# A change to a kernel

A Trainium2 kernel in raw Bass. Each change is traced through the code before it is run; then its result is given, and at the end why.

## The inputs

From the reference program:

~~~python
D_MODEL = 1024
BATCH = 1
SEQ = 512
DEPTH = 2
DEC_BATCH = 8
DEC_SEQ = 1
PAST_LEN = 2048
PAGE_SIZE = 128
N_A_LAYERS = DEPTH // 2
N_B_LAYERS = DEPTH - N_A_LAYERS
D_FF = 2816
HG_HEADS = 8
HG_DK = D_MODEL // HG_HEADS
HG_DV = D_MODEL // HG_HEADS
HG_CHUNK = 64
MLA_HEADS = 8
QK_NOPE = 128
QK_ROPE = 64
V_HEAD = 128
KV_RANK = 256
Q_RANK = 384
ROPE_THETA = 10000.0
Q_BLOCK = 128
EPS = 1e-6
SM_SCALE = (QK_NOPE + QK_ROPE) ** -0.5
kernel_name = 'hgrn2_mla_yoco_macaron_step'
_drawn_inputs = setup_inputs
def setup_inputs(seed: int = 0) -> dict:
    key = jax.random.key(seed)
    ks = iter(jax.random.split(key, 40))
    D = D_MODEL
    n_pages = PAST_LEN // PAGE_SIZE
    n_pool = (DEC_BATCH * n_pages * 5) // 4
    def nrm(shape, scale):
        return scale * jax.random.normal(next(ks), shape, jnp.float32)
    def gain(shape):
        return 1.0 + nrm(shape, 0.02)
    page_table = jax.random.permutation(next(ks), n_pool)[: DEC_BATCH * n_pages]
    page_table = page_table.reshape(DEC_BATCH, n_pages).astype(jnp.int32)
    return {
        'x_prompt': nrm((BATCH, SEQ, D), 1.0),
        'x_sample': nrm((DEC_BATCH, DEC_SEQ, D), 1.0),
        'c_prompt': nrm((BATCH, D), 1.0),
        'c_sample': nrm((DEC_BATCH, D), 1.0),
        'state_hgrn': nrm((N_A_LAYERS, DEC_BATCH, HG_HEADS, HG_DK, HG_DV), 0.5),
        'cache_ckv': nrm((n_pool, PAGE_SIZE, KV_RANK), 1.0),
        'cache_krope': nrm((n_pool, PAGE_SIZE, QK_ROPE), 1.0),
        'page_table': page_table,
        'w_ada': nrm((DEPTH, D, 9 * D), 0.5 * D ** -0.5),
        'b_ada': nrm((DEPTH, 9 * D), 0.02),
        'g_norm': gain((DEPTH, 3, D)),
        'w_ffn_gu': nrm((DEPTH, 2, D, 2 * D_FF), D ** -0.5),
        'w_ffn_down': nrm((DEPTH, 2, D_FF, D), D_FF ** -0.5),
        'hg_w_in': nrm((N_A_LAYERS, D, 4 * D), D ** -0.5),
        'hg_lb': nrm((N_A_LAYERS + 1, D), 0.5),
        'hg_g_out': gain((N_A_LAYERS, D)),
        'hg_w_out': nrm((N_A_LAYERS, D, D), D ** -0.5),
        'kv_w_ada': nrm((D, 2 * D), 0.5 * D ** -0.5),
        'kv_b_ada': nrm((2 * D,), 0.02),
        'kv_g_norm': gain((D,)),
        'kv_w_down': nrm((D, KV_RANK + QK_ROPE), D ** -0.5),
        'kv_g_latent': gain((KV_RANK,)),
        'kv_w_uk': nrm((KV_RANK, MLA_HEADS, QK_NOPE), KV_RANK ** -0.5),
        'kv_w_uv': nrm((KV_RANK, MLA_HEADS, V_HEAD), KV_RANK ** -0.5),
        'q_w_down': nrm((N_B_LAYERS, D, Q_RANK), D ** -0.5),
        'q_g_norm': gain((N_B_LAYERS, Q_RANK)),
        'q_w_up': nrm((N_B_LAYERS, Q_RANK, MLA_HEADS, QK_NOPE + QK_ROPE), Q_RANK ** -0.5),
        'attn_w_out': nrm((N_B_LAYERS, MLA_HEADS * V_HEAD, D), (MLA_HEADS * V_HEAD) ** -0.5),
        'g_final': gain((D,)),
    }
def setup_inputs(seed=0):
    import zlib
    import numpy as np
    out = dict(_drawn_inputs(seed))
    spreads = {}
    factors = {'cache_ckv': 5.157,
     'cache_krope': 8.0,
     'g_norm': 3.114,
     'hg_g_out': 8.0,
     'kv_g_norm': 8.438,
     'kv_g_latent': 8.012,
     'q_g_norm': 8.0,
     'g_final': 2.732,
     'kv_b_ada': 2.759}
    for name, (base, spread) in spreads.items():
        noise = np.random.default_rng([zlib.crc32(name.encode()), seed]).standard_normal(out[name].shape)
        drawn = base * np.exp(spread * noise) if base else spread * noise
        out[name] = __import__('jax').numpy.asarray(drawn.astype(out[name].dtype))
    for name, factor in factors.items():
        out[name] = (out[name] * factor).astype(out[name].dtype)
    return out
~~~

## The kernel

This version passes the check below. Parts that the changes do not touch are left out, as marked.

~~~python
from contextlib import ExitStack, contextmanager
import concourse.bass as bass
from concourse import mybir
F32 = mybir.dt.float32
F32R = mybir.dt.float32r
U32 = mybir.dt.uint32
I32 = mybir.dt.int32
ALU = mybir.AluOpType
ACT = mybir.ActivationFunctionType
AX_X = mybir.AxisListType.X
P = 128
D = 1024
KD = D // P
NP = 512
NS = 8
NT = NP + NS
HT = NT // 2
DFF = 2816
MF = DFF // P
MFA = 12
MFB = MF - MFA
H = 8
KV = 256
RK = KV // P
RQ = 384
QK = RQ // P
ROPE = 64
PAST = 2048
PAGE = 128
NPG = PAST // PAGE
SEQS = 1 + NS
EPS = 1e-6
SM_SCALE = (P + ROPE) ** -0.5
RAW = 4
AHEAD = 2
SLOT = 2048
LAND = 64
ADA_W = 256
ADA_L = 9 * D // ADA_W
C_L0, C_KV, C_L1 = 0, 72, 88
NMOD = 160
V_NORM, V_FINAL, V_KVN, V_LAT, V_Q, V_HG, V_LB = 0, 48, 56, 64, 66, 69, 77
NVEC = 93
NEG = -3.0e38
K_ID, K_ROT, K_CAUS, K_COMB, K_NEW, K_END = 0, 128, 256, 384, 400, 464
ADA_FIRST = 14
ADA_FFN = MF
ADA_TAIL = ADA_L - ADA_FFN - H
def _stream():
    def ffn(with_ada):
        out = []
        for mn in (MFA, MFB):
            out += [SLOT] * (mn * (2 if with_ada else 1)) + [mn // 2 * 256] * 8
        return out
    return ([SLOT] * ADA_FIRST + ffn(True) + [SLOT] * (4 * H + ADA_TAIL + 4) + ffn(True) + [SLOT, KD * P] + ffn(False)
            + [SLOT, KD * P] + [QK * 384, RK * 256, RK * 256] * 4 + [RK * D] + [SLOT] * 4 + ffn(False))
STREAM = _stream()
SLOTS = len(STREAM)
class Tally:
    def __init__(self):
        self.n, self.per, self.i = {}, {}, None
    def add(self, key, by=1):
        self.n[key] = self.n.get(key, 0) + by
    def at(self, key, extra=0, times=1):
        v = self.n.get(key, 0) * times + extra
        if self.i is not None and self.per.get(key, 0):
            return self.i * (self.per[key] * times) + v
        return v
    def words(self, k):
        passes = range(self.count if self.i is not None else 1)
        assert len({STREAM[k + n * self.per.get("split", 0)] for n in passes}) == 1, k
        return STREAM[k]
    @contextmanager
    def loop(self, eng, count, per):
        before = dict(self.n)
        with eng.Fori(0, count) as i:
            self.i, self.per, self.count = i, per, count
            yield i
        self.i = None
        for k in list(self.n):
            step = self.n[k] - before.get(k, 0)
            assert step == per.get(k, 0), (k, step, per.get(k, 0))
            self.n[k] = before.get(k, 0) + count * step
        self.per = {}
def hgrn_events(project):
    t = (lambda a, n: [("tiles", a, n)]) if project else (lambda a, n: [])
    ada = (lambda j: [("ada", j, 0)]) if project else (lambda j: [])
    comb = (lambda j: [("comb", j, 0)]) if project else (lambda j: [])
    g = lambda kind, j=0: [(kind, j, 0)]
    return (g("vt") + t(0, 3) + g("level", 0) + t(3, 3) + g("level", 1) + t(6, 3) + g("level", 2) + t(9, 3)
            + g("level", 3) + t(12, 2) + g("outer", 0) + t(14, 2) + ada(0) + g("level", 4) + t(16, 2) + comb(0)
            + g("level", 5) + t(18, 2) + g("outer", 1) + t(20, 2) + g("level", 6) + t(22, 2) + g("level", 7)
            + t(24, 2) + g("kt") + t(26, 2) + g("state") + t(28, 2) + g("out") + t(30, 2) + ada(1)
            + g("outs") + comb(1))
def last_events():
    events, out, h = hgrn_events(False), [], 0
    for e in events:
        out.append(e)
        if e[0] in ("level", "outer") and h < H - 1:
            out.append(("norm", h, 0))
            h += 1
    return out + [("norm", n, 0) for n in range(h, H + 1)]
def project_events():
    return [("fresh", 0, 16), ("ada", 0, 0), ("tiles", 16, 8), ("comb", 0, 0), ("tiles", 24, 8), ("ada", 1, 0),
            ("comb", 1, 0)]
def build(nc, a, y_prompt, y_sample, st_prompt, st_sample, ckv_prompt, kr_prompt, ckv_sample, kr_sample):
    ctx = ExitStack()
    with ctx:
        at = [(nc.sbuf_base + 63) // 64 * 64]
        def place(name, shape, dt=F32, where=None):
            words = 1
            for s in shape[1:]:
                words *= s
            off = at[0] if where is None else where
            if where is None:
                at[0] += (4 * words + 63) // 64 * 64
            return nc.alloc_sbuf_tensor_at(name, list(shape), dt, offset=off)
        def group(first, *parts):
            out, off = [], first
            for name, shape, dt in parts:
                words = 1
                for s in shape[1:]:
                    words *= s
                out.append(place(name, shape, dt, off))
                off += (4 * words + 63) // 64 * 64
            return out, off
        def sem(name):
            return ctx.enter_context(nc.semaphore(name))
# ... lines 129 to 131 left out
        raw = [place(f"raw{r}", [P, SLOT]) for r in range(RAW)]
        w_lo = [place(f"w_lo{r}", [P, SLOT], F32R, at[0] - 4 * SLOT * (RAW - r)) for r in range(RAW)]
        w_hi = place("w_hi", [P, RAW, SLOT], F32R)
# ... lines 135 to 191 left out
        (qc_hi, qc_lo, qn, qrz, qr, kn, vh, ukt), e8 = group(
            pages_end, ("qc_hi", [P, QK, NT], F32R), ("qc_lo", [P, QK, NT], F32R),
            ("qn", [P, 2, NT], F32), ("qrz", [P, NT], F32), ("qr", [P, 2, NT], F32), ("kn", [P, 2, NP], F32),
            ("vh", [P, 4, 2 * P], F32), ("ukt", [P, 2, RK, P], F32))
# ... lines 196 to 211 left out
        ps = ctx.enter_context(nc.psum_tensor("ps", [P, 8, 512], F32))
        pair = [ps[:, 2 * b:2 * b + 2, 0:HT] for b in range(3)]
        def two(ap):
            return ap.rearrange("p (h n) -> p h n", h=2)
# ... lines 216 to 221 left out
        split_done = sem("lo_half_written")
# ... lines 223 to 245 left out
        gate_read = sem("gate_chunk_read")
        up_read = sem("up_chunk_read")
        hid_done = sem("hidden_chunk_split")
        res_done = sem("residual_chunk_multiplied")
        x_upd = sem("x_chunk_updated")
# ... lines 251 to 324 left out
        def _(sp):
            T = Tally()
            def slot(loads):
                k = T.n.get("slot", 0)
                r = k % RAW
                if k >= RAW:
                    sp.wait_ge(slot_used, T.at("slot", 1 - RAW))
                for dst, src in loads(raw[r][:]):
                    sp.dma_start(dst, src).then_inc(landed[r], LAND // len(loads(raw[r][:])))
                T.add("slot")
            def columns(view, col, width, k0=0, kn=KD):
                h = (kn + 1) // 2
                def loads(w):
                    d = w[:, 0:kn * width].rearrange("p (k n) -> p k n", k=kn)
                    return [(d[:, 0:h, :], view[:, k0:k0 + h, bass.ds(col, width)]),
                            (d[:, h:kn, :], view[:, k0 + h:k0 + kn, bass.ds(col, width)])]
                return slot(loads)
            def gate_up(view, m):
                def loads(w):
                    d = w.rearrange("p (k g n) -> p k g n", k=KD, g=2)
                    return [(d[:, :, g, :], view[:, :, g, bass.ds(m * P, P)]) for g in range(2)]
                return slot(loads)
            def ada_run(view, first, n):
                for j in range(min(4, n)):
                    columns(view, (first + j) * ADA_W, ADA_W)
                full = max(0, n - 4) // 4
                if full:
                    with T.loop(sp, full, {"slot": 4}) as i:
                        for j in range(4):
                            columns(view, i * (4 * ADA_W) + (first + 4 + j) * ADA_W, ADA_W)
                for j in range(4 + 4 * full, n):
                    columns(view, (first + j) * ADA_W, ADA_W)
            def ffn(l, j, ada=None):
                for m0, mn, kn in ((0, MFA, MFA // 2), (MFA, MFB, MFB // 2)):
                    if ada is not None:
                        view, first = ada
                        with T.loop(sp, mn // 2, {"slot": 4}) as i:
                            for q in range(2):
                                gate_up(gu_v[l, j], i * 2 + (m0 + q))
                                columns(view, i * (2 * ADA_W) + (first + m0 + q) * ADA_W, ADA_W)
                    else:
                        with T.loop(sp, mn // 4, {"slot": 4}) as i:
                            for q in range(4):
                                gate_up(gu_v[l, j], i * 4 + (m0 + q))
                        for q in range(mn // 4 * 4, mn):
                            gate_up(gu_v[l, j], m0 + q)
                    with T.loop(sp, 2, {"slot": 4}) as i:
                        for q in range(2):
                            for s in range(2):
                                columns(dn_v[l, j], i * 512 + q * 256, 256, m0 + s * kn, kn)
            def hgrn_project(h):
                def loads(w, g0=0):
                    d = w.rearrange("p (k g n) -> p k g n", k=KD, g=2)
                    return [(d[:, :, g, :], hg_v[:, :, g0 + g, bass.ds(h * P, P)]) for g in range(2)]
                slot(loads)
                columns(kvada_v, h * ADA_W, ADA_W)
                slot(lambda w: loads(w, 2))
                columns(ada_v[1], h * ADA_W, ADA_W)
# ... lines 383 to 401 left out
                def loads(w, hp=hp):
                    d = w[:, 0:QK * 384].rearrange("p (k n) -> p k n", k=QK)
                    out = []
                    for s in range(2):
                        out.append((d[:, :, s * P:(s + 1) * P], qu_v[:, :, 2 * hp + s, 0:P]))
                        out.append((d[:, :, 256 + s * ROPE:256 + (s + 1) * ROPE], qu_v[:, :, 2 * hp + s, P:P + ROPE]))
                    return out
# ... lines 409 to 414 left out
            def pages(seq, q):
                sp.wait_ge(pages_used, T.at("seq", 1))
                for p in range(NPG):
                    v = sp.value_load(pt_sb[0:1, bass.ds(seq * NPG + p, 1)], min_val=0, max_val=top)
                    sp.dma_start(pg[q][:, p, :], ckv_pages[:, bass.ds(v, 1), :].rearrange("p a r -> p (a r)")
                                 ).then_inc(pages_in[q][2 * p // NPG], 16)
                    sp.dma_start(pgk[q][:, p, :], kr_pages[:, bass.ds(v, 1), :].rearrange("p a r -> p (a r)")
                                 ).then_inc(pages_in[q][2 * p // NPG], 16)
                T.add("seq")
# ... lines 424 to 438 left out
        def _(pool):
            T = Tally()
# ... lines 441 to 462 left out
            def head_in(h, q):
                pool.dma_start(ss[:, q, :, :], st_in_v[bass.ds(h, 1)].rearrange("a k b v -> k (a b) v")
                               ).then_inc(ss_in[q], 16)
# ... lines 466 to 508 left out
        def _(pe):
            T = Tally()
            def split():
                pe.wait_ge(split_done, T.at("slot", 1))
            def slabs(kn, width):
                b = T.n.get("slot", 0) % RAW
                return (w_hi[:, b, 0:kn * width].rearrange("p (k n) -> p k n", k=kn),
                        w_lo[b][:, 0:kn * width].rearrange("p (k n) -> p k n", k=kn))
            def tile(out, wh, wl, xh, xl, start, stop):
                for t in range(2):
                    c = slice(t * HT, (t + 1) * HT)
                    pe.matmul(out[:, t, :], wh, xh[:, c], start=start, stop=False)
                    pe.matmul(out[:, t, :], wh, xl[:, c], start=False, stop=False)
                    mm = pe.matmul(out[:, t, :], wl, xh[:, c], start=False, stop=stop)
                return mm
            def chunk(out, hi, lo, col, xh, xl, kn, fresh=False):
                for k in range(kn):
                    if fresh:
                        pe.wait_ge(hn_done, T.at("hn", k + 1))
                    mm = tile(out, hi[:, k, col:col + P], lo[:, k, col:col + P], xh[:, k, :], xl[:, k, :],
                              k == 0, k == kn - 1)
                return mm
            def ada():
                hi, lo = slabs(KD, ADA_W)
                if T.n.get("ada", 0) or T.i is not None:
                    pe.wait_ge(rows_copied, T.at("ada"))
                split()
                for k in range(KD):
                    pe.matmul(ps[0:18, 6, 0:ADA_W], sc18[:, k, :], hi[:, k, :], start=(k == 0), stop=False)
                    mm = pe.matmul(ps[0:18, 6, 0:ADA_W], sc18[:, k, :], lo[:, k, :], start=False, stop=(k == 7))
                mm.then_inc(slot_used, 1)
                T.add("slot")
                T.add("ada")
            def ada_comb():
                pe.wait_ge(rows_copied, T.at("ada"))
                if T.n.get("comb", 0) or T.i is not None:
                    pe.wait_ge(mods_added, T.at("comb"))
                for j in range(2):
                    mm = pe.matmul(ps[:, 7, j * SEQS:(j + 1) * SEQS], rows[:, j * P:(j + 1) * P], comb,
                                   start=True, stop=True)
                mm.then_inc(comb_done, 1)
                T.add("comb")
# ... lines 551 to 558 left out
                            ada()
                            ada_comb()
                for j in range(4 + 4 * full, n):
                    ada()
                    ada_comb()
            def sum_squares(n, out=2):
                for c in range(n):
                    pe.wait_ge(sq_done, T.at("sq", c + 1))
                    for t in range(2):
                        mm = pe.matmul(pair[out][:, t, :], ones[:], sq[:, c % 2, t * HT:(t + 1) * HT],
                                       start=(c == 0), stop=(c == n - 1))
                    mm.then_inc(stats_done, 1)
                T.add("sq", n)
                T.add("root")
            def x_squares():
                pe.wait_ge(xsq_added, T.at("xn", KD, KD))
                for t in range(2):
                    mm = pe.matmul(pair[2][:, t, :], ones[:], rstd[:, t * HT:(t + 1) * HT], start=True, stop=True)
                mm.then_inc(x_stats, 1)
                T.add("xn")
            def fresh_pair(hi, lo):
                for k in range(KD):
                    pe.wait_ge(hn_done, T.at("hn", k + 1))
                    ends = []
                    for m in range(2):
                        c = slice(m * P, (m + 1) * P)
                        ends.append(tile(pair[m], hi[:, k, c], lo[:, k, c], hn_hi[:, k, :], hn_lo[:, k, :], k == 0,
                                         k == KD - 1))
                T.add("hn", KD)
                return ends
            def hidden(fresh=False, combine=False):
                hi, lo = slabs(KD, 2 * P)
                split()
                pe.wait_ge(gate_read, T.at("up", 1))
                if fresh:
                    pe.wait_ge(up_read, T.at("up", 1))
                    gate_end, up_end = fresh_pair(hi, lo)
                    gate_end.then_inc(gate_done, 1)
                    up_end.then_inc(slot_used, 1)
                    T.add("up")
                    T.add("slot")
                    return
                chunk(pair[0], hi, lo, 0, hn_hi, hn_lo, KD).then_inc(gate_done, 1)
                if combine:
                    ada_comb()
                pe.wait_ge(up_read, T.at("up", 1))
                chunk(pair[1], hi, lo, P, hn_hi, hn_lo, KD).then_inc(slot_used, 1)
                T.add("up")
                T.add("slot")
            def down(kn):
                with T.loop(pe, 2, {"slot": 4, "res": 4}):
                    for q in range(2):
                        for s in range(2):
                            hi, lo = slabs(kn, 256)
                            split()
                            for m in range(2):
                                if s == 0:
                                    pe.wait_ge(x_upd, T.at("res", m + 1))
                                for k in range(kn):
                                    c = slice(m * P, (m + 1) * P)
                                    mm = tile(pair[m], hi[:, k, c], lo[:, k, c], hid_hi[:, s * kn + k, :],
                                              hid_lo[:, s * kn + k, :], s == 0 and k == 0, s == 1 and k == kn - 1)
                                if s == 1 and m == 0:
                                    mm.then_inc(res_done, 1)
                            mm.then_inc(slot_used, 1)
                            T.add("slot")
                        T.add("res", 2)
            def ffn(with_ada):
                for half, mn in ((0, MFA), (1, MFB)):
                    pe.wait_ge(x_upd, T.at("res", 2))
                    by_hand = 2 if with_ada else mn % 4 or 4
                    for m in range(by_hand):
                        hidden(half == 0 and m == 0, with_ada and (half or m))
                        if with_ada:
                            ada()
                    if with_ada:
                        with T.loop(pe, (mn - 2) // 2, {"slot": 4, "up": 2, "ada": 2, "comb": 2}):
                            for q in range(2):
                                hidden(False, True)
                                ada()
                    else:
                        with T.loop(pe, (mn - by_hand) // 4, {"slot": 4, "up": 4}):
                            for q in range(4):
                                hidden()
                    T.add("hid", mn)
                    pe.wait_ge(hid_done, T.at("hid"))
                    down(mn // 2)
                if with_ada:
                    ada_comb()
            def out_projection(fresh):
                for s in range(4):
                    hi, lo = slabs(KD, 256)
                    split()
                    if fresh and s == 0:
                        pe.wait_ge(x_upd, T.at("res", 2))
                        ends = fresh_pair(hi, lo)
                    for m in range(2):
                        if fresh and s == 0:
                            mm = ends[m]
                        else:
                            pe.wait_ge(x_upd, T.at("res", m + 1))
                            mm = chunk(pair[m], hi, lo, m * P, hn_hi, hn_lo, KD)
                        mm.then_inc(slot_used if m else res_done, 1)
                    T.add("slot")
                    T.add("res", 2)
            def hgrn_step(events, q, first):
                def att():
                    b = T.n.get("att", 0) % 2
                    pe.wait_ge(att_read[b], T.at(f"att{b}", 1))
                    T.add("att")
                    T.add(f"att{b}")
                    return ps[:, 4 + b, :], att_done[b]
                for kind, j, n in events:
                    if kind == "fresh":
                        split()
                        i_end, f_end = fresh_pair(*slabs(KD, 2 * P))
                        i_end.then_inc(proj_mid, 1)
                        f_end.then_inc(slot_used, 1)
                        T.add("slot")
                    elif kind == "tiles":
                        for idx in range(j, j + n):
                            c, k = divmod(idx, KD)
                            hi, lo = slabs(KD, 2 * P)
                            if k == 0:
                                if c == 0:
                                    split()
                                    if not first:
                                        pe.wait_ge(i_read, T.at("proj"))
                                elif c == 1:
                                    if not first:
                                        pe.wait_ge(g_read, T.at("proj"))
                                elif c == 2:
                                    split()
                                    pe.wait_ge(q_read, T.at("proj", 1))
                                else:
# ... lines 694 to 717 left out
                    elif kind == "level":
# ... lines 719 to 721 left out
                        for c in range(4):
                            s = slice(c * P, (c + 1) * P)
                            mm = pe.matmul(out[:, s], kk[:, q, s], qs[:, q, s], start=True, stop=True)
                        mm.then_inc(done, 1)
# ... lines 726 to 745 left out
                    elif kind == "out":
                        out, done = att()
                        for c in range(4):
                            s = slice(c * P, (c + 1) * P)
                            if c == 1:
                                pe.wait_ge(st_done, T.at("head", 1))
# ... lines 752 to 951 left out
            def turn(g, q):
                b = 4 * (g % 2)
                pe.wait_ge(ct_copied_a, T.at("ct", g + 1))
                pe.wait_ge(ct_copied_d, T.at("ct", g + 1))
                for p in range(4):
                    for r in range(RK):
                        pe.transpose(ps[:, b + r, p * P:(p + 1) * P], pg[q][:, 4 * g + p, r * P:(r + 1) * P], ident)
                    mm = pe.transpose(ps[0:ROPE, b + 2, p * P:(p + 1) * P], pgk[q][:, 4 * g + p, :], ident)
                mm.then_inc(ct_t, 1)
            def scores(g, q):
                pe.wait_ge(ct_copied_a, T.at("ct", g + 3))
                pe.wait_ge(ct_copied_d, T.at("ct", g + 3))
                if g >= 2:
                    pe.wait_ge(sc_copied, T.at("ct", g - 1))
                o = ps[0:H, 3 + 4 * (g % 2), :]
                for r in range(RK):
                    pe.matmul(o, qsamp[:, q, r, :], cts[g % 2][:, r, :], start=(r == 0), stop=False)
                pe.matmul(o, qsamp[0:ROPE, q, 2, :], cts[g % 2][0:ROPE, 2, :], start=False, stop=True
                          ).then_inc(sc_mul, 1)
            def first_turns(q):
                pe.wait_ge(pages_in[q][0], T.at(f"seq{q}", 16 * NPG, 16 * NPG))
                T.add(f"seq{q}")
                turn(0, q)
                turn(1, q)
# ... lines 976 to 1045 left out
        def _(act):
            T = Tally()
            def split_hi():
                k = T.n.get("split", 0)
                if k == SLOTS:
                    return
                r = k % RAW
                turns = LAND * (k // RAW + 1)
                if T.i is not None:
                    turns = T.i * (LAND * T.per["split"] // RAW) + turns
                act.wait_ge(landed[r], turns)
                n = T.words(k)
                act.activation(w_hi[:, r, 0:n], raw[r][:, 0:n], ACT.Copy).then_inc(hi_done, 1)
                T.add("split")
            def ada():
                split_hi()
                act.wait_ge(slot_used, T.at("slot", 1))
                if T.n.get("ada", 0):
                    act.wait_ge(comb_done, T.at("ada"))
                act.activation(rows[:], ps[0:2 * SEQS, 6, 0:ADA_W], ACT.Copy).then_inc(rows_copied, 1)
                T.add("slot")
                T.add("ada")
            def ada_run(n):
                for j in range(min(4, n)):
                    ada()
                full = max(0, n - 4) // 4
                if full:
                    with T.loop(act, full, {"slot": 4, "split": 4, "ada": 4}):
                        for j in range(4):
                            ada()
                for j in range(4 + 4 * full, n):
                    ada()
            def squares(n, source):
                for c in range(n):
                    src = source(c)
                    if T.n.get("sq", 0) + c >= 2:
                        act.wait_ge(stats_done, T.at("sq", c - 1))
                    act.activation(sq[:, c % 2, :], src, ACT.Square).then_inc(sq_done, 1)
                T.add("sq", n)
            def take_root(n, out=2):
                act.wait_ge(stats_done, T.at("sq"))
                act.activation(two(root[:]), pair[out], ACT.Sqrt, scale=1.0 / (n * P), bias=eps[:, 0:1]
                               ).then_inc(root_done, 1)
            def x_square(c, wait=None):
                if wait is not None:
                    act.wait_ge(*wait)
                if T.n.get("xn", 0) or c >= 2:
                    act.wait_ge(xsq_added, T.at("xn", c - 1, KD))
                act.activation(sq[:, c % 2, :], x[:, c, :], ACT.Square).then_inc(xsq_done, 1)
            def updated(c):
                return x_upd, T.at("res", 3 + c)
            def x_root_of():
                act.wait_ge(x_stats, T.at("xn", 1))
                act.activation(two(root[:]), pair[2], ACT.Sqrt, scale=1.0 / D, bias=eps[:, 0:1]).then_inc(x_root, 1)
                T.add("xn")
            def norm(base, fresh=True):
                if fresh:
                    x_root_of()
                for c in range(KD):
                    act.wait_ge(tn_done, T.at("hn", c + 1))
                    if c >= 2:
                        act.wait_ge(hn_done, T.at("hnd", c - 1))
                    mod = dict(scale=amod[:, c, 0:1], bias=mods[:, base + c, 0:1])
                    act.activation(tt[:, c % 2, 0:NP], tn[:, c % 2, 0:NP], ACT.Identity, **mod)
                    act.activation(hn_hi[:, c, 0:NP], tn[:, c % 2, 0:NP], ACT.Identity, **mod).then_inc(aff_done, 1)
                T.add("hn", KD)
                T.add("hnd", KD)
            def hidden():
                split_hi()
                act.wait_ge(gate_done, T.at("up", 1))
                if T.n.get("up", 0) >= 2:
                    act.wait_ge(up_read, T.at("up"))
                act.activation(two(sg[:, T.n.get("up", 0) % 2, :]), pair[0], ACT.Silu).then_inc(gate_read, 1)
                T.add("up")
                T.add("slot")
            def ffn(with_ada):
                for half, mn in ((0, MFA), (1, MFB)):
                    by_hand = 2 if with_ada else mn
                    for m in range(by_hand):
                        hidden()
                        if with_ada:
                            ada()
                    if with_ada:
                        with T.loop(act, (mn - 4) // 2, {"slot": 4, "split": 4, "up": 2, "ada": 2}):
                            for q in range(2):
                                hidden()
                                ada()
                        for m in range(2):
                            hidden()
                            ada()
                    for c in range(KD):
                        split_hi()
                        T.add("slot")
                        if half and c % 2:
                            x_square(c - 1, updated(c - 1))
                            x_square(c, updated(c))
                    T.add("res", KD)
            def out_projection():
                for c in range(0, KD, 2):
                    split_hi()
                    T.add("slot")
                    x_square(c, updated(c))
                    x_square(c + 1, updated(c + 1))
                T.add("res", KD)
            def hgrn_step(events, q, h):
                def att():
                    b = T.n.get("att", 0) % 2
                    T.add("att")
                    T.add(f"att{b}")
                    return ps[:, 4 + b, :], att_done[b], T.at(f"att{b}"), att_read[b]
# ... lines 1156 to 1302 left out
            def att():
                b = T.n.get("att", 0) % 2
                T.add("att")
                T.add(f"att{b}")
                return ps[:, 4 + b, :], att_done[b], T.at(f"att{b}"), att_read[b]
            for hp in range(4):
# ... lines 1309 to 1321 left out
                act.wait_ge(q_done, 4 * hp + 4)
                act.activation(kn[:], ps[:, 0:2, :], ACT.Copy).then_inc(q_copied, 1)
                src, done, count, read = att()
                act.wait_ge(done, count)
# ... lines 1326 to 1351 left out
            def copy_pages(g):
                b = 4 * (g % 2)
                act.wait_ge(ct_t, T.at("ct", g + 1))
                act.activation(cts[g % 2][:, 0:2, :], ps[:, b:b + 2, :], ACT.Copy).then_inc(ct_copied_a, 1)
            def copy_scores(g):
                act.wait_ge(sc_mul, T.at("ct", g + 1))
                act.activation(srow[:, g * 512:(g + 1) * 512], ps[0:H, 3 + 4 * (g % 2), :], ACT.Copy
                               ).then_inc(sc_copied, 1)
# ... lines 1360 to 1374 left out
                if more:
                    copy_pages(0)
                    copy_pages(1)
            copy_pages(0)
            copy_pages(1)
            with T.loop(act, NS // 2 - 1, per):
                sequence(True)
                sequence(True)
            sequence(True)
            sequence(False)
            T.add("slot")
            out_projection()
            norm(C_L1 + 48)
            ffn(False)
            x_root_of()
            for w in range(10):
                t, half = divmod(w, 2)
                act.wait_ge(y_t, w + 1)
                if t in (2, 3) and half == 0:
                    act.wait_ge(y_out[t % 2], 16)
                n = P if t < 4 else NS
                dst = ynat[:, t % 2, half * 512:(half + 1) * 512] if t < 4 else yns[:, half * 512:(half + 1) * 512]
                act.activation(dst, ps[0:n, 4 + w % 4, :], ACT.Copy).then_inc(y_copied, 1)
        @block.vector
        def _(dve):
            T = Tally()
            def link(ins):
                ins.then_inc(chain, 1)
                T.add("chain")
                dve.wait_ge(chain, T.at("chain"))
            def split_lo():
                k = T.n.get("split", 0)
                if k == SLOTS:
                    return
                r = k % RAW
                dve.wait_ge(hi_done, T.at("split", 1))
                n = T.words(k)
                dve.tensor_tensor(w_lo[r][:, 0:n], raw[r][:, 0:n], w_hi[:, r, 0:n], ALU.subtract).then_inc(split_done, 1)
                T.add("split")
            def add_mods(col):
                dve.wait_ge(comb_done, T.at("comb", 1))
                dve.tensor_tensor(mods[:, bass.ds(col, 2), :], ps[:, 7, 0:2 * SEQS].rearrange("p (c s) -> p c s", c=2),
                                  bias[:, bass.ds(col, 2)].unsqueeze(2).broadcast_to([P, 2, SEQS]), ALU.add
                                  ).then_inc(mods_added, 1)
                T.add("comb")
            def ada(col):
                split_lo()
                T.add("slot")
                add_mods(col)
            def ada_run(first, n):
                for j in range(min(4, n)):
                    ada(2 * (first + j))
                full = max(0, n - 4) // 4
                if full:
                    with T.loop(dve, full, {"slot": 4, "split": 4, "comb": 4}) as i:
                        for j in range(4):
                            ada(i * 8 + 2 * (first + 4 + j))
                for j in range(4 + 4 * full, n):
                    ada(2 * (first + j))
            def split_act(src, hi, lo, done=None):
                link(dve.tensor_copy(hi, src))
                ins = dve.tensor_tensor(lo, src, hi, ALU.subtract)
                if done is not None:
                    ins.then_inc(done, 1)
            def add_square(c):
                dve.wait_ge(xsq_done, T.at("xn", c + 1, KD))
                if c == 0:
                    return
                if c >= 2:
                    dve.wait_ge(xsq_added, T.at("xn", c, KD))
                first = sq[:, 0, :] if c == 1 else rstd[:]
                dve.tensor_tensor(rstd[:], first, sq[:, c % 2, :], ALU.add).then_inc(xsq_added, 2 if c == 1 else 1)
            def norm(base, gain, gate_base, factor, fresh=True):
                dve.wait_ge(mods_added, T.at("comb"))
                dve.scalar_tensor_tensor(amod[:], mods[:, base + KD:base + 2 * KD, :], 1.0,
                                         vec[:, gain:gain + KD].unsqueeze(2).broadcast_to([P, KD, SEQS]), ALU.add, ALU.mult)
                if gate_base is not None:
                    if T.n.get("res", 0):
                        dve.wait_ge(x_upd, T.at("res", 2, 2))
                    dve.tensor_scalar(gate[:], mods[:, gate_base:gate_base + KD, :].rearrange("p c s -> p (c s)"),
                                      factor, None, ALU.mult)
                if fresh:
                    add_square(KD - 1)
                    T.add("xn")
                    dve.wait_ge(x_root, T.at("xn"))
                    link(dve.reciprocal(rstd[:], root[:]))
                for c in range(KD + 1):
# ... lines 1462 to 1471 left out
                    else:
                        dve.wait_ge(aff_done, T.at("hn", c))
                        dve.tensor_tensor(hn_lo[:, c - 1, 0:NP], tt[:, (c - 1) % 2, 0:NP], hn_hi[:, c - 1, 0:NP],
                                          ALU.subtract).then_inc(hn_done, 1)
                T.add("hn", KD)
            def hidden(m, col=None):
                split_lo()
                if col is not None:
                    add_mods(col)
                dve.wait_ge(slot_used, T.at("slot", 1))
                dve.wait_ge(gate_read, T.at("up", 2))
                if T.n.get("up", 0):
                    dve.wait_ge(hid_done, T.at("up"))
                dve.tensor_tensor(two(hf[:]), pair[1], two(sg[:, T.n.get("up", 0) % 2, :]), ALU.mult).then_inc(up_read, 1)
                dve.wait_ge(up_read, T.at("up", 2))
                split_act(hf[:].unsqueeze(1), hid_hi[:, bass.ds(m, 1), :], hid_lo[:, bass.ds(m, 1), :], hid_done)
                T.add("up")
                T.add("slot")
            def residual(c, m):
                if m == 0:
                    dve.wait_ge(res_done, T.at("res", 1))
                else:
                    dve.wait_ge(slot_used, T.at("slot", 1))
# ... lines 1495 to 1501 left out
                dve.tensor_tensor(xc[:, :, NP:NT], xc[:, :, NP:NT], t9[:, m, 0:NS].unsqueeze(1), ALU.add
                                  ).then_inc(x_upd, 1)
            def down(squares):
                for c in range(0, KD, 2):
                    split_lo()
                    T.add("slot")
                    split_lo()
                    for m in range(2):
                        residual(c + m, m)
                        if squares and c + m >= 2:
                            add_square(c + m - 1)
                    T.add("slot")
                    T.add("res")
            def ffn(col=None):
                done = 0
                def with_ada(m):
                    hidden(m, col + 2 * (done - 1) if done else None)
                    split_lo()
                    T.add("slot")
                for half, mn in ((0, MFA), (1, MFB)):
                    if col is None:
                        for m in range(mn):
                            hidden(m)
                    else:
                        for m in range(2):
                            with_ada(m)
                            done += 1
                        with T.loop(dve, (mn - 4) // 2, {"slot": 4, "split": 4, "up": 2, "comb": 2, "chain": 2}) as i:
                            for q in range(2):
                                hidden(i * 2 + (2 + q), i * 4 + (col + 2 * (done - 1 + q)))
                                split_lo()
                                T.add("slot")
                        done += mn - 4
                        for m in range(mn - 2, mn):
                            with_ada(m)
                            done += 1
                    down(half == 1)
                if col is not None:
                    add_mods(col + 2 * (done - 1))
            def out_projection():
                for s in range(4):
                    split_lo()
                    for m in range(2):
                        residual(2 * s + m, m)
                        if 2 * s + m >= 2:
                            add_square(2 * s + m - 1)
                    T.add("slot")
                    T.add("res")
            def hgrn_step(events, q, h, hnext, ada_cols):
                def att():
                    b = T.n.get("att", 0) % 2
                    T.add("att")
                    T.add(f"att{b}")
                    return ps[:, 4 + b, :], att_done[b], T.at(f"att{b}"), att_read[b]
                for kind, j, n in events:
                    if kind in ("tiles", "fresh"):
                        if j % 16 == 0:
                            split_lo()
                        for c in range(4):
                            if not j < 8 * (c + 1) <= j + n:
                                continue
                            if c == 0:
                                dve.wait_ge(act_part, T.at("proj", 1, 2))
                                dve.tensor_tensor(two(qs[:, 1 - q, :]), pair[0], two(sgq[:]), ALU.mult).then_inc(q_read, 1)
                            elif c == 1:
                                dve.wait_ge(f_read, T.at("proj", 1))
                                lb, ub = low[:, 0, bass.ds(hnext, 1)], low[:, 1, bass.ds(hnext, 1)]
                                dve.tensor_scalar(fg[:, 1 - q, :], s1[:], ub, lb, ALU.mult, ALU.add)
                                dve.tensor_scalar(kk[:, 1 - q, :], s2[:], ub, None, ALU.mult).then_inc(fk_done, 1)
                                T.add("slot")
                            elif c == 3:
                                dve.wait_ge(act_part, T.at("proj", 2, 2))
                                dve.tensor_tensor(gg[:, bass.ds(hnext, 1), :].rearrange("p a (h n) -> p (a h) n", h=2),
                                                  pair[1], two(sgg[:]), ALU.mult).then_inc(g_read, 1)
                                T.add("slot")
                                T.add("proj")
                    elif kind == "norm":
                        hgrn_norm(j)
                    elif kind == "ada":
                        split_lo()
                        T.add("slot")
                    elif kind == "comb":
                        add_mods(ada_cols[j])
                    elif kind == "level":
                        src, done, count, read = att()
                        dve.wait_ge(done, count)
                        qh, kh, fh = qs[:, q, 0:NP], kk[:, q, 0:NP], fg[:, q, 0:NP]
                        if j == 0:
                            link(dve.memset(attn[:], 0.0))
# ... lines 1591 to 1607 left out
                    elif kind == "state":
# ... lines 1609 to 1612 left out
                        for c in range(1, 4):
                            ins = dve.scalar_tensor_tensor(st[:, c, :], st[:, c - 1, :], tot[:, NP - 8 + c:NP - 7 + c],
                                                           src[:, c * P:(c + 1) * P], ALU.mult, ALU.add)
                            if c < 3:
                                link(ins)
                        ins.then_inc(st_done, 1)
                        dve.wait_ge(st_done, T.at("head", 1))
                        dve.sem_inc(read, 1)
                    elif kind == "outer":
# ... lines 1622 to 1626 left out
                        for b in range(4):
                            t = 4 * j + b
                            ins = dve.scalar_tensor_tensor(ss[:, q, t, :], ss[:, q, t, :], fg[:, q, NP + t:NP + t + 1],
                                                           kvo[:, b, :], ALU.mult, ALU.add)
                        ins.then_inc(ss_done, 1)
                    elif kind in ("vt", "kt", "out", "outs"):
                        att()
# ... lines 1634 to 1636 left out
            def hgrn_norm(h):
                if h < ADA_TAIL:
                    split_lo()
                    T.add("slot")
                if h >= 1:
# ... lines 1642 to 1652 left out
            def small_norm(chunks, n, gain, hi, lo):
                dve.wait_ge(root_done, T.at("root", 1))
                T.add("root")
                link(dve.reciprocal(tn[:, 1, :], root[:]))
                for c in range(n):
                    link(dve.scalar_tensor_tensor(chunks[:, c, :], chunks[:, c, :], vec[:, gain + c:gain + c + 1],
                                                  tn[:, 1, :], ALU.mult, ALU.mult))
                    split_act(chunks[:, c, :], hi[:, c, :], lo[:, c, :])
            dve.sem_inc(up_read, 1)
            dve.sem_inc(x_upd, 2)
            dve.sem_inc(ss_done, 1)
            dve.sem_inc(ct_copied_d, 2)
# ... lines 1665 to 1673 left out
            link(dve.tensor_copy(sc18[:, :, 0:SEQS], scv))
            dve.tensor_tensor(sc18[:, :, SEQS:], scv, sc18[:, :, 0:SEQS], ALU.subtract).then_inc(sc_done, 1)
            dve.wait_ge(start_c, 2)
            dve.tensor_tensor(low[:, 0, :], vec[:, V_LB:V_LB + H], vec[:, V_LB + H:V_LB + 2 * H], ALU.subtract
# ... lines 1678 to 1733 left out
            def att():
                b = T.n.get("att", 0) % 2
                T.add("att")
                T.add(f"att{b}")
                return ps[:, 4 + b, :], att_done[b], T.at(f"att{b}"), att_read[b]
            for hp in range(4):
# ... lines 1740 to 1747 left out
                for s in range(2):
                    rp = slice(s * ROPE, (s + 1) * ROPE)
                    ins = dve.tensor_tensor(qr[rp, s, :], qr[rp, s, :], tn_m[rp, :], ALU.add)
                ins.then_inc(rope_done, 1)
                split_lo()
                T.add("slot")
# ... lines 1754 to 1792 left out
            def copy_rope(g):
                dve.wait_ge(ct_t, T.at("ct", g + 1))
                dve.tensor_copy(cts[g % 2][0:ROPE, 2, :], ps[0:ROPE, 4 * (g % 2) + 2, :]).then_inc(ct_copied_d, 1)
            def queries(seq, q):
                for r in range(RK):
                    dve.tensor_copy(qsamp[:, q, r, :].unsqueeze(1), ql[:, r, bass.ds(seq, 1), :])
                dve.tensor_copy(qsamp[0:ROPE, q, RK, :].unsqueeze(1), qrs[:, bass.ds(seq, 1), :]).then_inc(qs_ready, 1)
# ... lines 1800 to 1834 left out
            link(dve.tensor_copy(hn_hi[:, :, NP:NT], heads))
            dve.tensor_tensor(hn_lo[:, :, NP:NT], heads, hn_hi[:, :, NP:NT], ALU.subtract).then_inc(os_split, 1)
            out_projection()
            norm(C_L1 + 48, V_NORM + 40, C_L1 + 64, 0.5)
# ... lines 1839 to 1845 left out
_INS = ["x_prompt", "x_sample", "c_prompt", "c_sample", "state_hgrn", "cache_ckv", "cache_krope", "page_table", "w_ada",
# ... lines 1847 to 1849 left out
_OUTS = [(1, NP, D), (NS, 1, D), (1, 1, H, P, P), (1, NS, H, P, P), (1, NP, KV), (1, NP, ROPE), (NS, 1, KV),
         (NS, 1, ROPE)]
def _tables():
# ... lines 1853 to 1855 left out
    half = ROPE // 2
# ... lines 1857 to 1872 left out
    ang = (pos[None, :] * np.tile(freq, 4)[:, None]).astype(np.float32)
    rotary = np.stack([np.cos(ang), np.sin(ang)], axis=1).astype(np.float32)
    return {"consts": c, "level_masks": masks, "rotary": rotary}
def kernel(**inputs):
# ... lines 1877 to 1884 left out
    for name, a in given.items():
        arrays[f"in_{name}"] = a
        aps[name] = nc.dram_tensor(f"in_{name}", a.shape, _mybir.dt.from_np(a.dtype), kind="ExternalInput").ap()
    outs = [nc.dram_tensor(f"out_{i}", s, _mybir.dt.float32, kind="ExternalOutput").ap() for i, s in enumerate(_OUTS)]
# ... lines 1889 to 1892 left out
~~~

## The check

Each version is built for the chip and then run in the instruction-level simulator with its race detector on. The run must end, and the outputs must be finite and agree with the reference within bounds. A version can fail by a data race, a semaphore race, a deadlock, NaN or inf, wrong values, a read of memory that it has not written, or a refusal by the build. The simulator fills memory that was never written with NaN and refuses most reads of bytes that still belong to an earlier tile.

## Change 1, to the kernel above

~~~diff
--- before.py
+++ after.py
@@ -586,11 +586,14 @@
                                          k == KD - 1))
                 T.add("hn", KD)
                 return ends
-            def hidden(fresh=False, combine=False):
+            def hidden(fresh=False, combine=False, first=False):
                 hi, lo = slabs(KD, 2 * P)
                 split()
                 pe.wait_ge(gate_read, T.at("up", 1))
+                if first:
+                    pe.wait_ge(x_upd, T.at("res", 1))
                 if fresh:
+                    pe.wait_ge(x_upd, T.at("res", 2))
                     pe.wait_ge(up_read, T.at("up", 1))
                     gate_end, up_end = fresh_pair(hi, lo)
                     gate_end.then_inc(gate_done, 1)
@@ -602,6 +605,8 @@
                 if combine:
                     ada_comb()
                 pe.wait_ge(up_read, T.at("up", 1))
+                if first:
+                    pe.wait_ge(x_upd, T.at("res", 2))
                 chunk(pair[1], hi, lo, P, hn_hi, hn_lo, KD).then_inc(slot_used, 1)
                 T.add("up")
                 T.add("slot")
@@ -611,9 +616,13 @@
                         for s in range(2):
                             hi, lo = slabs(kn, 256)
                             split()
+                            if q == 0:
+                                pe.wait_ge(hid_done, T.n["hid"] - (0 if s else kn))
                             for m in range(2):
                                 if s == 0:
                                     pe.wait_ge(x_upd, T.at("res", m + 1))
+                                    if q == 0:
+                                        pe.wait_ge(up_read if m else gate_read, T.at("up", 1))
                                 for k in range(kn):
                                     c = slice(m * P, (m + 1) * P)
                                     mm = tile(pair[m], hi[:, k, c], lo[:, k, c], hid_hi[:, s * kn + k, :],
@@ -625,10 +634,9 @@
                         T.add("res", 2)
             def ffn(with_ada):
                 for half, mn in ((0, MFA), (1, MFB)):
-                    pe.wait_ge(x_upd, T.at("res", 2))
                     by_hand = 2 if with_ada else mn % 4 or 4
                     for m in range(by_hand):
-                        hidden(half == 0 and m == 0, with_ada and (half or m))
+                        hidden(half == 0 and m == 0, with_ada and (half or m), m == 0)
                         if with_ada:
                             ada()
                     if with_ada:
@@ -641,7 +649,6 @@
                             for q in range(4):
                                 hidden()
                     T.add("hid", mn)
-                    pe.wait_ge(hid_done, T.at("hid"))
                     down(mn // 2)
                 if with_ada:
                     ada_comb()
@@ -1402,15 +1409,18 @@
                 ins.then_inc(chain, 1)
                 T.add("chain")
                 dve.wait_ge(chain, T.at("chain"))
-            def split_lo():
+            def split_lo(part=None):
                 k = T.n.get("split", 0)
                 if k == SLOTS:
                     return
                 r = k % RAW
                 dve.wait_ge(hi_done, T.at("split", 1))
                 n = T.words(k)
-                dve.tensor_tensor(w_lo[r][:, 0:n], raw[r][:, 0:n], w_hi[:, r, 0:n], ALU.subtract).then_inc(split_done, 1)
-                T.add("split")
+                c = {None: slice(0, n), 0: slice(0, n // 2), 1: slice(n // 2, n)}[part]
+                ins = dve.tensor_tensor(w_lo[r][:, c], raw[r][:, c], w_hi[:, r, c], ALU.subtract)
+                if part != 0:
+                    ins.then_inc(split_done, 1)
+                    T.add("split")
             def add_mods(col):
                 dve.wait_ge(comb_done, T.at("comb", 1))
                 dve.tensor_tensor(mods[:, bass.ds(col, 2), :], ps[:, 7, 0:2 * SEQS].rearrange("p (c s) -> p c s", c=2),
@@ -1555,8 +1565,10 @@
                     return ps[:, 4 + b, :], att_done[b], T.at(f"att{b}"), att_read[b]
                 for kind, j, n in events:
                     if kind in ("tiles", "fresh"):
-                        if j % 16 == 0:
+                        if j == 16 or kind == "fresh":
                             split_lo()
+                        elif j in (6, 9):
+                            split_lo(j // 9)
                         for c in range(4):
                             if not j < 8 * (c + 1) <= j + n:
                                 continue
~~~

### Trace

1. The diff, in order.
 - PE `hidden` gains `first`: waits on `x_upd` at res+1 before the gate chunk (`pair[0]`, PSUM banks 0-1) and at res+2 before the up chunk (`pair[1]`, banks 2-3). The fresh branch waits for res+2.
 - PE `down`: at q == 0, new `hid_done` waits per s, and new `gate_read`/`up_read` waits per m when s == 0.
 - PE `ffn`: the `x_upd` wait at the top and the full `hid_done` wait before `down` go; `m == 0` is passed as `first`.
 - DVE `split_lo`: optional `part`, writing half of `w_lo[r]`; `split_done` and the tally move only when part is not 0.
 - DVE `hgrn_step`: the split at tiles j == 0 moves to j == 6 (first half) and j == 9 (second half).

2. `x_upd` values. DVE starts with `dve.sem_inc(x_upd, 2)` and each residual adds 1; PE counts `res` by 2 per pair. With R residuals behind, `x_upd` = R+2 means all are done, and R+1 means all but the last. In the first ffn R = 0, so the waits are for 1 and 2, both met by the start value. In half 1 of that ffn R = 8: the gate chunk needs 9, so seven residuals, including number 6 (m = 0, the last reader of `pair[0]`), are done. The up chunk needs 10, so residual 7 (m = 1, reading `pair[1]`) is done. Does the gate chunk then race with residual 7? They use banks 0-1 and 2-3. Different banks; no conflict.

3. Did the removed top wait guard anything else? Before the first matmul of half 1, PE now reads `hn_hi`/`hn_lo`, unchanged since half 0. `ada_comb` runs between gate and up, writing bank 7 from `rows`, with its own waits on `rows_copied` and `mods_added`. The bodies of residual are partly left out, but its printed end uses `t9` and `x`, and its role as reader of `pair[m]` agrees with the existing m+1 waits in `down`. In half 0, `fresh_pair` writes both pairs alternately, and the fresh branch waits for res+2 before it. Every call with m == 0 passes `first`, and no other ffn path writes a pair before that call.

4. `hid_done` counts. DVE adds 1 per hidden chunk through `split_act(..., hid_done)`, and its own wait `hid_done, T.at("up")` shows one increment per `up`. On PE, `T.add("hid", mn)` precedes `down`. First half: n = 12, kn = 6, s = 0 waits 6 and s = 1 waits 12. It reads `hid_hi[:, s * kn + k]`: chunks 0-5, then 6-11. Second half: n = 22, kn = 5, waits 17 and 22; 17 is 12 + 5, chunks 0-4. The counts match. In the loop, `T.n["hid"]` is a plain number, correct for both trips since `hid` does not advance; on trip 1 it is already met. For q == 1 there is no wait, but PE passed the full wait earlier in the same queue.

5. Can `down` overwrite a pair still being read? Formerly the full `hid_done` covered both readers. Now s == 0, m == 0 waits `gate_read` at up+1, and m == 1 waits `up_read` at up+1. After 12 hiddens that is 13. `up_read` starts at 1 by `dve.sem_inc(up_read, 1)`. The start of `gate_read` is in unseen ACT lines, but DVE needs `gate_read` at `T.at("up", 2)` for its own chunk, so it also starts at 1. Thus 13 means twelve Silu reads of `pair[0]`, respectively twelve multiplies from `pair[1]`, complete. `up` is absent from the loop's per, so `T.at` is constant there. Can DVE reading `pair[1]` collide with PE writing `pair[0]`? Banks differ, as in step 2.

6. Deadlock in `down`? For s = 1 PE waits for the last hidden split. DVE's last `hidden` needs `slot_used` from the last up chunk, `gate_read` from ACT, and with ada the comb already issued by PE's combine; none lies behind PE's `down`. The weight slots for `down` are split by DVE ahead or at the head of `down(squares)`, before `residual` waits on `res_done`. `res_done` follows q's s == 1. No cycle. The next half's DVE write of `hid_hi` follows the last residual, whose `slot_used` wait covers all down matmuls, so early chunk writes cannot overtake their readers.

7. `split_lo` by halves. For a hgrn slot n = 2048: part 0 covers 0:1024, part 1 covers 1024:2048, together everything. `w_lo[r]` lies at `at[0] - 4*SLOT*(RAW-r)`, which is `raw[r]`: an in-place subtraction. The halves are disjoint bytes, so part 1 does not read a part 0 result. Each waits `hi_done` at the same `T.at("split", 1)`, since part 0 does not advance the tally. Operand kinds are unchanged.

8. Only part 1 increments `split_done`. Does PE's wait cover part 0? The Trainium skill states that VectorE's queue is strict FIFO, and that a next op does not start until the pipe empties, save for unheld instructions; it also warns that DRAIN is no visibility fence for same-engine reads. Here part 0 and part 1 are separated by level 2's work, whose `att` waits and DVE operations, including its linked chain in printed form at level 0, stand between. At j = 6 the tile event itself also issues the multiply into `qs[:, 1 - q, :]` with `q_read`. Part 0 therefore finishes several in-order instructions before part 1's completion raises the semaphore.

9. Which events hit the new conditions? `hgrn_events(True)` has tiles at 0, 3, 6, 9, 12, 14, 16, and so on: one part 0, one part 1, one full at 16, plus ada(0) and ada(1): four splits per head, as before. `project_events` has fresh (full) and tiles 16, 24: the same count as before. `last_events` has no tiles. Between 6 and 9 only a level event lies, so no other `split_lo` takes the half-done slot.

10. Is the delayed slot in time? Splits run two ahead: the split formerly at j = 0 serves the slot PE first needs at c == 2, tile 16. PE's tile 0 slot was split at the previous head's j == 16, and its ada(0) slot at the previous ada(1). DVE at j = 9 needs ACT's `hi_done`, the `act_part` wait at j = 6 and earlier level results, not PE's tile 16. No cycle.

11. What does the lost `hi_done` wait at j = 0 leave uncovered? DVE's level 0 now may precede ACT's split. Level 0 waits on `att_done` from PE before `memset(attn[:])`; PE matmuls complete in program order, so the previous head's PE reads of `attn` are done. Parts of level and ACT's hgrn events are left out, so hidden reliance there cannot be excluded. The first ACT-fed use after the half split itself, the c == 0 multiply at j = 6, has its own `act_part` wait.

12. Weighing: the riskiest new access is PE's write to `pair[1]` in `down` while DVE finishes its last hidden chunk, closed by `pe.wait_ge(up_read if m else gate_read, T.at("up", 1))`. The unfenced first half of `w_lo` is next, closed by in-order DVE execution up to part 1's increment. No printed line gives a fault; a pass is forecast.

Verdict before the run: it passes the check (chance of passing: 86 in 100).

### Result

The version passed the check.

## Why change 1 passed

A near version failed with a data race:

~~~text
PsumBankConflict: PSUM bank conflict (core 0): PE WRITE(ps) and the earlier Activation READ(ps) both use PSUM bank 0, partitions 0-31, and nothing orders them: the earlier instruction is Activation instruction #107 and engine PE is only synchronized with Activation instructions through #106.
Prior Instruction I-15328 : ACT Activation wait:S[up_chunk_read]>=11 out=[dt.float32@sg_100_set+520:[[1040, 128], [1, 520]]] in=[dt.float32@ps_set:[[4096, 128], [512, 2], [1, 260]], 0, 1, 0] func=ActivationFunctionType.Silu  update:S[gate_chunk_read]++1
[cut]
~~~

From that version to this one:

~~~diff
--- before.py
+++ after.py
@@ -622,4 +622,6 @@
                                 if s == 0:
                                     pe.wait_ge(x_upd, T.at("res", m + 1))
+                                    if q == 0:
+                                        pe.wait_ge(up_read if m else gate_read, T.at("up", 1))
                                 for k in range(kn):
                                     c = slice(m * P, (m + 1) * P)
~~~

The place most easily broken is `down` with `q == 0`. The change drops `pe.wait_ge(hid_done, T.at("hid"))`, which in the passing kernel held PE until all `mn` chunks were split, and so until every read of both pairs had finished. The new s = 0 wait covers only the earlier total plus `kn`: 6 of 12 in the first half.

The near version lacks just `pe.wait_ge(up_read if m else gate_read, T.at("up", 1))`. Its message names a PE write against an Activation Silu read of `ps` bank 0, unordered. That Silu waits on `up_chunk_read>=11`, ACT's `act.wait_ge(up_read, T.at("up"))` at up = 11, so it is the twelfth hidden of the first half. PE's own last `hidden` waits `gate_read` at 12, which with the start value 1 covers eleven Silus. The twelfth reads `pair[0]` while `down` at m = 0 may write it.

The added wait asks for 13, so twelve Silus are done. At m = 1 the same line asks `up_read` for 13, covering the twelfth multiply from `pair[1]`; without it that side is likely racy too (not run).

The rule, two engines in one PSUM bank and quadrant need an order, comes from the message and also from the Trainium skill on PSUM.

On a chip. No chip run of this version is shown, and a pass in the simulator leaves that open.

The trace in hindsight. The forecast was right. Step 5 decided it: "13 means twelve Silu reads" recounts correctly, 1 from the start plus 12, and DVE's `gate_read` wait at `T.at("up", 2)` supports the start value whose line is not printed. No step's conclusion is false, but step 8 counts among the work between the two parts a link that is printed only under `if j == 0:`, and level 0 runs before part 0. Step 12 named the `pair[1]` side as riskiest; the near run failed on `pair[0]`, and the one quoted line closes both. Step 4's 6, 12, 17 and 22 recount. The pass settles, for the simulator, step 11's doubt about the moved `hi_done` wait and step 8's about the two-part split. Steps 8, 10 and 11 rested partly on left-out lines: the level bodies, the use of `AHEAD`, and ACT's hgrn events.

To carry over. When a full wait on a product is cut to a partial one, list every reader of the PSUM banks that the old wait also covered, and check that the new waits count the last read of each.
